# A change to a kernel

A Trainium2 kernel in Tile for eight cores. Each change is traced through the code before it is run; then its result is given, and at the end why.

## The inputs

From the reference program:

~~~python
D_MODEL = 1024
BATCH = 1
SEQ = 512
DEPTH = 1
CONV_DIM = 512
CONV_WIDTH = 3
N_HEADS = 16
N_KV_HEADS = 4
HEAD_DIM = 64
GROUP = N_HEADS // N_KV_HEADS
CMP_LEN = 32
CMP_STRIDE = 16
CMP_HIDDEN = 256
SEL_LEN = 64
SEL_TOP = 16
WINDOW = 512
Q_BLOCK = 64
N_NSA_BRANCHES = 3
D_FF = -(-8 * D_MODEL // (3 * 256)) * 256
EPS = 1e-6
Q_COLS = N_HEADS * HEAD_DIM
KV_COLS = N_KV_HEADS * HEAD_DIM
IN_SIZES = (CONV_DIM, CONV_DIM, CONV_DIM, Q_COLS,
            KV_COLS, KV_COLS, KV_COLS, KV_COLS, KV_COLS, KV_COLS,
            N_NSA_BRANCHES * N_HEADS, D_MODEL, D_MODEL)
IN_COLS = sum(IN_SIZES)
kernel_name = "hybrid_shortconv_nsa_gated_merge"
_drawn_inputs = setup_float32
def setup_float32(seed: int = 0) -> dict:
    key = jax.random.key(0)
    ks = jax.random.split(key, 20)
    L = DEPTH
    nrm = lambda k, shape, fan_in: jax.random.normal(k, shape, jnp.float32) * (fan_in ** -0.5)
    gain = lambda k, shape: 1.0 + 0.05 * jax.random.normal(k, shape, jnp.float32)
    return {
        "x": jax.random.normal(ks[0], (BATCH, SEQ, D_MODEL), jnp.float32),
        "w_in": nrm(ks[1], (L, D_MODEL, IN_COLS), D_MODEL),
        "conv_w": nrm(ks[2], (L, CONV_WIDTH, CONV_DIM), CONV_WIDTH),
        "w_conv_out": nrm(ks[3], (L, CONV_DIM, D_MODEL), CONV_DIM),
        "cmp_pos_k": 0.1 * jax.random.normal(ks[4], (L, CMP_LEN, HEAD_DIM), jnp.float32),
        "cmp_w1_k": nrm(ks[5], (L, CMP_LEN * HEAD_DIM, CMP_HIDDEN), CMP_LEN * HEAD_DIM),
        "cmp_w2_k": nrm(ks[6], (L, CMP_HIDDEN, HEAD_DIM), CMP_HIDDEN),
        "cmp_pos_v": 0.1 * jax.random.normal(ks[7], (L, CMP_LEN, HEAD_DIM), jnp.float32),
        "cmp_w1_v": nrm(ks[8], (L, CMP_LEN * HEAD_DIM, CMP_HIDDEN), CMP_LEN * HEAD_DIM),
        "cmp_w2_v": nrm(ks[9], (L, CMP_HIDDEN, HEAD_DIM), CMP_HIDDEN),
        "w_attn_out": nrm(ks[10], (L, Q_COLS, D_MODEL), Q_COLS),
        "w_o": nrm(ks[11], (L, D_MODEL, D_MODEL), D_MODEL),
        "g_mix": gain(ks[12], (L, D_MODEL)),
        "g_ffn": gain(ks[13], (L, D_MODEL)),
        "w_gate": nrm(ks[14], (L, D_MODEL, D_FF), D_MODEL),
        "w_up": nrm(ks[15], (L, D_MODEL, D_FF), D_MODEL),
        "w_down": nrm(ks[16], (L, D_FF, D_MODEL), D_FF),
        "g_final": gain(ks[17], (D_MODEL,)),
    }
def setup_float32(seed=0):
    import zlib
    import numpy as np
    out = dict(_drawn_inputs(seed))
    spreads = {}
    factors = {'cmp_pos_k': 32.685, 'cmp_pos_v': 3.527}
    for name, (base, spread) in spreads.items():
        noise = np.random.default_rng([zlib.crc32(name.encode()), seed]).standard_normal(out[name].shape)
        drawn = base * np.exp(spread * noise) if base else spread * noise
        out[name] = __import__('jax').numpy.asarray(drawn.astype(out[name].dtype))
    for name, factor in factors.items():
        out[name] = (out[name] * factor).astype(out[name].dtype)
    return out
def setup_inputs():
    return {k: jnp.asarray(v).astype(jnp.bfloat16) for k, v in setup_float32(0).items()}
~~~

## The kernel

This version passes the check below.

~~~python
from concourse import mybir
import concourse.bass as bass
from concourse.libnrt import PhysicalAddress, get_dma_mask_from_physical, logical_to_physical_core_id
from concourse.masks import make_identity, make_causal_mask
ACT = mybir.ActivationFunctionType
ALU = mybir.AluOpType
AX = mybir.AxisListType
BF = mybir.dt.bfloat16
F32 = mybir.dt.float32
I32 = mybir.dt.int32
ALL8 = ("core_a", "core_b", "hbm")
G8 = [list(range(8))]
EPS = 1e-6
NEG = -1.0e30
def input_shard_spec():
    return {
        "w_gate": (None, None, ALL8),
        "w_up": (None, None, ALL8),
        "w_down": (None, ALL8, None),
    }
def kernel(tc, ins, outs):
    nc = tc.nc
    out = outs[0]
    x = ins["x"]
    win = ins["w_in"]
    PE, DVE, SC, GP, SP = nc.tensor, nc.vector, nc.scalar, nc.gpsimd, nc.sync
    pid = nc.partition_id()
    kvh = pid // 2
    with tc.sbuf_pool(name="cst", bufs=1) as C, tc.sbuf_pool(name="wk", bufs=2) as W, \
            tc.sbuf_pool(name="tiny", bufs=4) as T, \
            tc.psum_pool(name="p2", bufs=2) as P, tc.psum_pool(name="p1", bufs=1) as P1:
        def bank(tag, shape=(128, 512), dt=F32):
            return (P if tag in ("pp", "s", "st") else P1).tile(list(shape), dt, name="b_" + tag, tag=tag)
        side = pid % 2
        gm = C.tile([8, 128], BF, name="gm")
        gf = C.tile([8, 128], BF, name="gf")
        pos = C.tile([16, 128], BF, name="pos")
        xtt = C.tile([128, 4, 1024], BF, name="xtt", tag="xt")
        xt = [xtt[:, t, :] for t in range(4)]
        def wload(dst, start, n):
            SP.dma_start(out=dst, in_=win[0, :, bass.ds(start, n)].rearrange("(k p) f -> p k f", p=128))
        wq = C.tile([128, 8, 128], BF, name="wq", tag="x_a")
        wkk = C.tile([128, 8, 128], BF, name="wkk", tag="x_b")
        wvg = C.tile([128, 8, 134], BF, name="wvg")
        wg48 = C.tile([128, 8, 48], BF, name="wg48")
        wxc = C.tile([128, 8, 128], BF, name="wxc", tag="x_c")
        wbh = C.tile([128, 8, 128], BF, name="wbh")
        wgc = C.tile([128, 8, 128], BF, name="wgc", tag="x_e")
        wga = C.tile([128, 8, 128], BF, name="wga", tag="x_f")
        w1 = C.tile([128, 16, 256], BF, name="w1", tag="w1")
        w2 = C.tile([128, 2, 64], BF, name="w2")
        for t in range(3):
            SP.dma_start(out=xt[t], in_=x[0, 128 * t:128 * (t + 1), :])
        xn = C.tile([128, 512], BF, name="xn")
        rr0 = C.tile([128, 64], F32, name="rr0")
        R = C.tile([128, 8, 64], F32, name="R")
        cw = C.tile([128, 3], BF, name="cw")
        wco = C.tile([128, 4, 1024], BF, name="wco")
        sel = C.tile([128, 16], BF, name="sel")
        wao = C.tile([128, 8, 1024], BF, name="wao")
        wo = C.tile([128, 8, 1024], BF, name="wo")
        wg = C.tile([128, 8, 352], BF, name="wg")
        wu = C.tile([128, 8, 352], BF, name="wu")
        wd = C.tile([128, 3, 1024], BF, name="wd")
        gfin = C.tile([128, 256], BF, name="gfin")
        idn = C.tile([128, 128], BF, name="idn")
        warm = C.tile([128, 1], F32, name="warm")
        epst = C.tile([128, 1], F32, name="epst")
        onesf = C.tile([128, 128], F32, name="onesf")
        onesb = C.tile([128, 128], BF, name="onesb")
        one1 = C.tile([1, 1], F32, name="one1")
        cm = C.tile([128, 128], BF, name="cm")
        kaug = [C.tile([128, 512], BF, name=f"kaug{b}") for b in range(2)]
        qaug = [C.tile([128, 512], BF, name=f"qaug{h}") for h in range(2)]
        vaug = C.tile([128, 2, 4, 65], BF, name="vaug")
        mc = C.tile([128, 4, 32], F32, name="mc")
        vcb = C.tile([64, 128], BF, name="vcb")
        upad = C.tile([128, 258], BF, name="upad")
        quad = C.tile([128, 4, 32], F32, name="quad")
        def periodic(ap, period, value):
            GP.memset(ap, 0.0)
            for o in range(0, 128, period):
                GP.affine_select(out=ap, in_=ap, compare_op=ALU.not_equal, fill=value, base=-o,
                                 pattern=[[0, n] for n in ap.shape[1:-1]] + [[-1, period]], channel_multiplier=1)
        gmT = C.tile([128, 8], F32, name="gmT")
        gfT = C.tile([128, 8], F32, name="gfT")
        posT = C.tile([128, 16], BF, name="posT")
        snd = C.tile([64, 96], BF, name="snd")
        KV = C.tile([64, 8, 96], BF, name="KV")
        nT = C.tile([128, 8, 512], BF, name="nT", tag="big0")
        oT = C.tile([128, 8, 64], BF, name="oT")
        bcv = C.tile([64, 8, 64], BF, name="bcv")
        Gc = C.tile([128, 8, 64], BF, name="Gc")
        Ga = C.tile([128, 8, 64], BF, name="Ga")
        oA = C.tile([128, 8, 64], BF, name="oA")
        bA = C.tile([64, 8, 64], BF, name="bA")
        GcA = C.tile([128, 8, 64], BF, name="GcA")
        GaA = C.tile([128, 8, 64], BF, name="GaA")
        perm = lambda ap: ap.rearrange("p (t s a) -> p t s a", t=4, s=8)
        own = lambda ap: ap.rearrange("p s (t a) -> p t s a", t=4)
        def behind(tiles, ap):
            for t in tiles:
                DVE.tensor_copy(t, ap)
        with tc.manual_schedule(engines={mybir.EngineType.PE, mybir.EngineType.DVE, mybir.EngineType.Activation, mybir.EngineType.Pool, mybir.EngineType.SP}):
            with tc.collective(replica_groups=G8, shared_outs=[bA[:], GcA[:], oA[:], GaA[:], R[:], KV[:]], sems=6) as cc:
                DVE.memset(epst[:], EPS)
                SC.activation(warm[:], epst[:], ACT.Sqrt)
                SC.dma_start(out=gm[:], in_=ins["g_mix"][0, :].rearrange("(k p) -> k p", p=128))
                SC.dma_start(out=xt[3], in_=x[0, 384:512, :])
                apid = nc.scalar.partition_id()
                SC.dma_start(out=xn[:], in_=x[0, bass.ds(apid * 64, 64), :].rearrange("r (h f) -> (r h) f", h=2))
                for kh in range(2):
                    for o, c in enumerate((3072, 3584)):
                        SP.dma_start(out=wkk[:, 4 * kh:4 * kh + 4, 64 * o:64 * o + 64], in_=win[0, 512 * kh:512 * kh + 512, bass.ds(c + kvh * 64, 64)].rearrange("(k p) f -> p k f", p=128))
                wload(wq[:], 1536 + pid * 128, 128)
                wload(wxc[:, :, 0:64], 2560 + side * 256 + kvh * 64, 64)
                wload(wxc[:, :, 64:128], 512 + pid * 64, 64)
                dumb = C.tile([128, 128], BF, name="dumb")
                DVE.memset(dumb[:], 0.0)
                DVE.memset(onesf[:], 1.0 / 1024)
                DVE.memset(onesb[:], 1.0 / 1024)
                DVE.memset(one1[:], 1.0)
                for b in range(2):
                    DVE.memset(qaug[b][64:128, :], 0.0)
                    DVE.memset(kaug[b][64:128, :], 0.0)
                DVE.memset(vaug[:], 1.0)
                make_identity(nc, idn[:])
                for b in range(2):
                    GP.affine_select(out=kaug[b][64:66, :], in_=kaug[b][64:66, :], compare_op=ALU.not_equal, fill=1.0,
                                     base=-b, pattern=[[0, 512]], channel_multiplier=1)
                make_causal_mask(nc, cm[:], mask_val=NEG)
                GP.memset(upad[0:64, 0:2], 0.0)
                GP.memset(vcb[:], 0.0)
                GP.memset(mc[:], 0.0)
                GP.affine_select(out=mc[:], in_=mc[:], compare_op=ALU.is_ge, fill=NEG, base=-31, pattern=[[128, 4], [-16, 32]], channel_multiplier=1)
                dum = bank("o")
                def spin(n):
                    for _ in range(n):
                        PE.matmul(dum[:, 0:128], lhsT=dumb[:], rhs=dumb[:], start=True, stop=True)
                spin(18)
                pg = bank("m", (128, 64), BF)
                PE.transpose(pg[:, 0:8], gm[:], idn[0:8, 0:8])
                DVE.tensor_copy(gmT[:], pg[:, 0:8])
                jk2 = C.tile([128, 512], BF, name="jk2")
                jkn = C.tile([128, 512], BF, name="jkn")
                ssn = C.tile([128, 1], F32, name="ssn")
                two = C.tile([128, 64], F32, name="two")
                DVE.tensor_reduce(two[:], idn[:].rearrange("p (r h) -> p r h", h=2), axis=AX.X, op=ALU.add)
                DVE.tensor_scalar(two[:], two[:], 1.0 / 1024, None, op0=ALU.mult)
                pss = bank("m", (128, 68))
                for n, t in enumerate((0, 1, 3, 2)):
                    pt = [bank("pp", (128, 5, 128), BF), bank("s", (128, 3, 128), BF)]
                    for k in (0, 5, 1, 6, 2, 7, 3, 4):
                        PE.transpose(pt[k // 5][:, k % 5, :], xt[t][:, 128 * k:128 * k + 128], idn[:])
                    if n == 3:
                        SC.activation(jkn[:], xn[:], ACT.Square, accum_out=ssn[:])
                    for k in range(5, 8):
                        SC.activation(nT[:, k, 128 * t:128 * t + 128], pt[1][:, k - 5, :], ACT.Copy, scale=gmT[:, k:k + 1])
                    for a, b in ((0, 2), (2, 5)) if n == 3 else ((0, 5),):
                        DVE.tensor_tensor(nT[:, a:b, 128 * t:128 * t + 128], pt[0][:, a:b], gmT[:, a:b].unsqueeze(2).to_broadcast([128, b - a, 128]), op=ALU.mult)
                    if n in (1, 2):
                        spin((0, 4, 2)[n])
                def proj(w, m):
                    ps = bank("pp")
                    for k in range(8):
                        PE.matmul(ps[0:m, :], lhsT=w[:, k, :], rhs=nT[:, k, :], start=(k == 0), stop=(k == 7))
                    return ps
                def mul(out, a, b):
                    DVE.tensor_tensor(out, a, b, op=ALU.mult)
                Rn = R[:].rearrange("p r i -> p (r i)")
                PE.matmul(pss[:, 0:64], lhsT=ssn[:].to_broadcast([128, 128]), rhs=two[:], start=True, stop=True)
                SC.activation(rr0[:], pss[:, 0:64], ACT.Sqrt, bias=epst[:])
                pkk = bank("pp")
                for k in range(8):
                    PE.matmul(pkk[:], lhsT=wkk[:, k, :], rhs=nT[:, k, :], start=(k == 0), stop=(k == 7))
                DVE.reciprocal(rr0[:], rr0[:])
                inc = cc.remote_dma_broadcast_einops(R[:], rr0[:], remote_sem=cc.sems[4], repeat="R p f -> S p R f")
                cc.wait_inc(cc.sems[4], inc, acquire=[R[:]])
                behind((wvg[0:1, 0, 0:1],), rr0[0:1, 0:1])
                SC.activation(warm[:], epst[:], ACT.Exp)
                wload(wvg[:, :, 0:64], 3328 + kvh * 64, 64)
                wload(wvg[:, :, 64:128], 3840 + kvh * 64, 64)
                wload(wg48[:], 4096, 48)
                SP.dma_start(out=gf[:], in_=ins["g_ffn"][0, :].rearrange("(k p) -> k p", p=128))
                wload(wbh[:, :, 0:64], 0 + pid * 64, 64)
                wload(wbh[:, :, 64:128], 1024 + pid * 64, 64)
                for arm in tc.SwitchCoreId([mybir.EngineType.SP]):
                    n = "kv"[arm.logical % 2]
                    SP.dma_start(out=pos[:], in_=ins[f"cmp_pos_{n}"][0].rearrange("(j p) d -> j (p d)", p=2))
                    SP.dma_start(out=w1[:], in_=ins[f"cmp_w1_{n}"][0].rearrange("(j q) f -> q j f", q=128))
                    SP.dma_start(out=w2[:], in_=ins[f"cmp_w2_{n}"][0].rearrange("(j q) f -> q j f", q=128))
                with nc.allow_non_contiguous_dma(reason="192 values"):
                    for o in range(2):
                        SP.dma_start(out=cw[64 * o:64 * o + 64, :], in_=ins["conv_w"][0, :, bass.ds(pid * 64, 64)].rearrange("k c -> c k"))
                wload(wga[:], 5168 + pid * 128, 128)
                wload(wgc[:], 4144 + pid * 128, 128)
                SP.dma_start(out=wco[:], in_=ins["w_conv_out"][0].rearrange("(r p) f -> p r f", p=128))
                def load_wao(a, b):
                    SP.dma_start(out=wao[:, a:b, :], in_=ins["w_attn_out"][0, 128 * a:128 * b, :].rearrange("(r p) f -> p r f", p=128))
                def load_wo(a, b):
                    SP.dma_start(out=wo[:, a:b, :], in_=ins["w_o"][0, 128 * a:128 * b, :].rearrange("(r p) f -> p r f", p=128))
                load_wao(0, 5)
                mul(kaug[0][0:64, :], pkk[0:64, :], Rn[0:64, :])
                mul(kaug[1][0:64, :], pkk[64:128, :], Rn[64:128, :])
                pq = proj(wq, 128)
                mul(qaug[0][0:64, :], pq[0:64, :], Rn[0:64, :])
                mul(qaug[1][0:64, :], pq[64:128, :], Rn[64:128, :])
                rv = C.tile([128, 4], F32, name="rv")
                rh = C.tile([128, 4], F32, name="rh")
                rd = C.tile([128, 4, 128], F32, name="rd", tag="f0")
                GP.tensor_tensor(rd[:], R[:].rearrange("p (t s) i -> p t (s i)", s=2), idn[:].unsqueeze(1).to_broadcast([128, 4, 128]), op=ALU.mult)
                DVE.tensor_copy(wvg[:, :, 128:134].rearrange("p k (b h) -> p k b h", h=2),
                                wg48[:].rearrange("p k (b h) -> p k b h", h=16)[:, :, :, bass.ds(2 * pid, 2)])
                R2 = C.tile([128, 512], F32, name="R2")
                GP.tensor_tensor(R2[64:128, :], Rn[64:128, :], Rn[64:128, :], op=ALU.mult)
                periodic(quad[:], 32, 1.0 / 1024)
                same = C.tile([16, 4, 16], F32, name="same")
                GP.memset(same[:], 0.0)
                GP.affine_select(out=same[:], in_=same[:], compare_op=ALU.not_equal, fill=1.0, base=0, pattern=[[0, 4], [-1, 16]], channel_multiplier=1)
                blk = C.tile([128, 16, 32], BF, name="blk")
                gat = C.tile([128, 4, 6], F32, name="gat")
                negm = [C.tile([128, 4, 2], BF, name=f"negm{h}") for h in range(2)]
                osum = C.tile([128, 4, 128], F32, name="osum")
                osb = C.tile([128, 4, 128], BF, name="osb")
                obc = C.tile([128, 4, 2, 64], F32, name="obc")
                kcm = C.tile([64, 32], BF, name="kcm")
                ge = C.tile([128, 2, 32], BF, name="ge")
                z = C.tile([128, 2, 32], F32, name="z")
                pce = C.tile([128, 4, 2, 32], BF, name="pce")
                ic = C.tile([128, 4, 2], F32, name="ic")
                cs = C.tile([128, 512], BF, name="cs")
                def stage_xc():
                    ps = bank("o")
                    for k in range(8):
                        PE.matmul(ps[:], lhsT=wxc[:, k, :], rhs=nT[:, k, :], start=(k == 0), stop=(k == 7))
                        yield
                    yield
                    yield
                    cvt = C.tile([64, 512], BF, name="cvt")
                    mul(cvt[:], ps[0:64, :], Rn[0:64, :])
                    SC.copy(cs[64:128, :], ps[64:128, :])
                    for p in range(2):
                        for jj in range(2):
                            ap = cvt[:, 16 * jj:16 * jj + 496].rearrange("d (n j p) -> d j n p", j=8, p=2)[:, :, :, p]
                            (GP.tensor_copy if p else SC.copy)(blk[64 * p:64 * p + 64, 8 * jj:8 * jj + 8, 0:31], ap)
                    GP.tensor_tensor(c2[64:128, :], cs[64:128, :], R2[64:128, :], op=ALU.mult)
                def stage_v():
                    for t2 in range(2):
                        pv = bank("mo"[t2], (128, 2, 134))
                        for t in range(2):
                            for k in range(8):
                                tt = 2 * t2 + t
                                PE.matmul(pv[:, t, :], lhsT=nT[:, k, 128 * tt:128 * tt + 128], rhs=wvg[:, k, :], start=(k == 0), stop=(k == 7))
                                if k % 4 == 3:
                                    yield
                        for t in range(2):
                            tt = 2 * t2 + t
                            SC.activation(vaug[:, :, tt, 0:64], pv[:, t, 0:128].rearrange("p (b d) -> p b d", b=2), ACT.Copy, scale=rv[:, tt:tt + 1])
                            SC.activation(gat[:, tt, :], pv[:, t, 128:134], ACT.Tanh, scale=rh[:, tt:tt + 1])
                cwf = C.tile([128, 3], F32, name="cwf")
                cv = C.tile([128, 256], F32, name="cv")
                bA2 = C.tile([128, 4, 64], BF, name="bA2")
                bs = C.tile([128, 256], BF, name="bs")
                c2 = C.tile([128, 512], F32, name="c2")
                def stage_h():
                    ph = bank("pp")
                    for k in range(8):
                        PE.matmul(ph[:], lhsT=wbh[:, k, :], rhs=nT[:, k, :], start=(k == 0), stop=(k == 7))
                        if k == 2:
                            DVE.tensor_scalar(gat[:], gat[:], 0.5, 0.5, op0=ALU.mult, op1=ALU.add)
                            DVE.tensor_copy(sel[:], idn[:, bass.ds(pid * 16, 16)])
                        yield
                    mul(upad[0:64, 2:258], ph[64:128, 0:256], c2[64:128, 0:256])
                    mul(upad[64:128, :], ph[64:128, 254:512], c2[64:128, 254:512])
                    for o in range(2):
                        mul(bs[64 * o:64 * o + 64, :], ph[0:64, 256 * o:256 * o + 256], Rn[0:64, 256 * o:256 * o + 256])
                def stage_taps():
                    DVE.tensor_scalar(cv[:], upad[:, 0:256], cwf[:, 0:1], None, op0=ALU.mult)
                    for k in (1, 2):
                        DVE.scalar_tensor_tensor(cv[:], in0=upad[:, k:k + 256], scalar=cwf[:, k:k + 1], in1=cv[:], op0=ALU.mult, op1=ALU.add)
                    for _ in range(4):
                        yield
                    for o in range(2):
                        hs = slice(64 * o, 64 * o + 64)
                        tp = lambda ap: ap.rearrange("p (t s a) -> p t s a", t=2, s=8)
                        GP.tensor_tensor(own(bcv[:])[:, 2 * o:2 * o + 2], tp(cv[hs]), tp(bs[hs]), op=ALU.mult)
                    swap(0, bA, bcv)
                    GP.tensor_copy(wo[0:1, 4, 0:1], bcv[0:1, 0, 0:1])
                    load_wo(4, 8)
                def stage_yconv():
                    for c in range(8):
                        for r in range(4):
                            PE.matmul(yc[:, c, :], lhsT=wco[:, r, 128 * c:128 * c + 128], rhs=bA2[:, r, :], start=(r == 0), stop=(r == 3))
                        if c % 2:
                            yield
                def stage_gate(w, dst, i, far, late):
                    ps = bank("pp")
                    for k in range(8):
                        PE.matmul(ps[:], lhsT=w[:, k, :], rhs=nT[:, k, :], start=(k == 0), stop=(k == 7))
                        yield
                    tg = W.tile([128, 512], F32, name="tg")
                    if dst is Ga:
                        SC.copy(tg[:], ps[:])
                        for _ in range(late):
                            yield
                        GP.tensor_tensor(tg[:], tg[:], Rn, op=ALU.mult)
                    else:
                        mul(tg[:], ps[:], Rn)
                        for _ in range(late):
                            yield
                    SC.activation(tg[:], tg[:], ACT.Tanh, scale=0.5)
                    yield
                    (DVE if dst is Gc else GP).tensor_scalar(own(dst[:]), perm(tg[:]), 0.5, 0.5, op0=ALU.mult, op1=ALU.add)
                    swap(i, far, dst)
                def stage_pos():
                    pg2 = bank("pp", (128, 64), BF)
                    PE.transpose(pg2[:, 0:8], gf[:], idn[0:8, 0:8])
                    PE.transpose(pg2[:, 32:48], pos[:], idn[0:16, 0:16])
                    DVE.tensor_copy(gfT[:], pg2[:, 0:8])
                    DVE.tensor_copy(posT[:], pg2[:, 32:48])
                    GP.tensor_copy(blk[:, :, 31:32], posT[:].unsqueeze(2))
                    GP.tensor_copy(cwf[:], cw[:])
                    yield
                def stage_hid():
                    pc = bank("m", (128, 2, 32))
                    for hc in range(2):
                        for j in range(16):
                            PE.matmul(pc[:, hc, :], lhsT=w1[:, j, 128 * hc:128 * hc + 128], rhs=blk[:, j, :], start=(j == 0), stop=(j == 15))
                            if j % 8 == 7:
                                yield
                    pcb = T.tile([128, 2], F32, name="pcb")
                    DVE.tensor_copy(pcb[:], pc[:, :, 31])
                    DVE.tensor_tensor(z[:], pc[:], pcb[:].unsqueeze(2).to_broadcast([128, 2, 32]), op=ALU.add)
                def stage_gelu():
                    z2 = C.tile([128, 2, 32], F32, name="z2")
                    mul(z2[:], z[:], z[:])
                    DVE.tensor_scalar(z2[:], z2[:], 0.044715, 1.0, op0=ALU.mult, op1=ALU.add)
                    mul(z2[:], z2[:], z[:])
                    for _ in range(4):
                        yield
                    th = C.tile([128, 2, 32], F32, name="th")
                    SC.activation(th[:], z2[:], ACT.Tanh, scale=0.7978845608028654)
                    yield
                    DVE.scalar_tensor_tensor(ge[:], in0=th[:], scalar=1.0, in1=z[:], op0=ALU.add, op1=ALU.mult)
                    yield
                    yield
                    pk = bank("m", (64, 96))
                    for hc in range(2):
                        PE.matmul(pk[:, 0:32], lhsT=w2[:, hc, :], rhs=ge[:, hc, :], start=(hc == 0), stop=(hc == 1))
                    for d in range(2):
                        for hc in range(2):
                            PE.matmul(pk[32 * d:32 * d + 32, 32:96], lhsT=ge[:, hc, :], rhs=w2[:, hc, :], start=(hc == 0), stop=(hc == 1))
                    SC.activation(snd[:], pk[:], ACT.Copy, scale=0.5)
                    inc = cc.remote_dma_broadcast_einops(KV[:], snd[:], remote_sem=cc.sems[5], repeat="R p f -> S p R f")
                    cc.wait_inc(cc.sems[5], inc, acquire=[KV[:]])
                    GP.tensor_copy(wao[0:1, 5, 0:1], snd[0:1, 0:1])
                    load_wao(5, 8)
                    load_wo(0, 4)
                    for _ in range(3):
                        yield
                    DVE.tensor_copy(kcm[:], KV[:, bass.ds(2 * kvh, 1), 0:32].rearrange("p o f -> p (o f)"))
                    for d in range(2):
                        GP.tensor_copy(vcb[32 * d:32 * d + 32, 64 * d:64 * d + 64], KV[32 * d:32 * d + 32, bass.ds(2 * kvh + 1, 1), 32:96].rearrange("p o f -> p (o f)"))
                    yield
                    yield
                def stage_cscore():
                    sc = bank("o", (128, 4, 2, 32))
                    for t in range(4):
                        for h in range(2):
                            PE.matmul(sc[:, t, h, :], lhsT=qaug[h][0:64, 128 * t:128 * t + 128], rhs=kcm[:], start=True, stop=True)
                    sm = C.tile([128, 4, 2, 32], F32, name="sm")
                    DVE.tensor_tensor(sm[:], sc[:], mc[:].unsqueeze(2).to_broadcast([128, 4, 2, 32]), op=ALU.add)
                    mx = C.tile([128, 4, 2], F32, name="mxc")
                    DVE.tensor_reduce(mx[:], sm[:], axis=AX.X, op=ALU.max)
                    DVE.tensor_scalar(mx[:], mx[:], -1.0e20, None, op0=ALU.max)
                    DVE.tensor_tensor(sm[:], sm[:], mx[:].unsqueeze(3).to_broadcast([128, 4, 2, 32]), op=ALU.subtract)
                    yield
                    yield
                    yield
                    SC.activation(pce[:], sm[:], ACT.Exp, scale=0.125)
                    yield
                    yield
                    pct = bank("m", (64, 512), BF)
                    for t in range(4):
                        PE.transpose(pct[:, 128 * t:128 * t + 128], pce[:, t].rearrange("p h n -> p (h n)"), idn[:])
                    dc = C.tile([128, 4, 2], F32, name="dc")
                    DVE.tensor_reduce(dc[:], pce[:], axis=AX.X, op=ALU.add)
                    DVE.tensor_scalar(ic[:], dc[:], 1e-30, None, op0=ALU.max)
                    DVE.reciprocal(ic[:], ic[:])
                    mul(ic[:], ic[:], gat[:, :, 0:2])
                    yield
                    pcs = C.tile([64, 512], BF, name="pcs")
                    SC.copy(pcs[:], pct[:])
                    yield
                    yield
                    oc = bank("o", (128, 4, 2, 64))
                    for t in range(4):
                        PE.matmul(oc[:, t].rearrange("p h d -> p (h d)"), lhsT=pcs[:, 128 * t:128 * t + 128], rhs=vcb[:], start=True, stop=True)
                    yield
                    mul(obc[:], oc[:], ic[:].unsqueeze(3).to_broadcast([128, 4, 2, 64]))
                def both(a, b):
                    live = [iter(a), iter(b)]
                    while live:
                        for g in list(live):
                            try:
                                next(g)
                            except StopIteration:
                                live.remove(g)
                                continue
                            yield
                def chain(*gs):
                    for g in gs:
                        yield from g
                def splice(g, n, h):
                    g = iter(g)
                    for _ in range(n):
                        next(g)
                        yield
                    yield from h
                    yield from g
                def row_max(h, nf, hook=None):
                    mt = T.tile([128, 4, 2], F32, name="mt")
                    for t in range(4):
                        n = 128 * (t + 1)
                        nb = 2 if t < 2 else 1
                        for b0 in range(0, 2, nb):
                            s = bank("s", (128, nb, 512 // nb))
                            for bi in range(nb):
                                PE.matmul(s[:, bi, 0:n], lhsT=qaug[h][:, n - 128:n], rhs=kaug[b0 + bi][:, 0:n], start=True, stop=False)
                                PE.matmul(s[:, bi, n - 128:n], lhsT=idn[:], rhs=cm[:], start=False, stop=True)
                            DVE.tensor_reduce(mt[:, t, b0:b0 + nb], s[:, :, 0:n], axis=AX.X, op=ALU.max)
                            fill(nf + (h == 0 and t < 2))
                        if t == 1 and hook:
                            hook()
                    DVE.tensor_scalar(negm[h][:], mt[:], -1.0, None, op0=ALU.mult)
                def put_max(h):
                    nm = bank("s", (66, 512), BF)
                    for t in range(4):
                        PE.transpose(nm[64:66, 128 * t:128 * t + 128], negm[h][:, t, :], idn[:])
                    SC.copy(qaug[h][64:66, :], nm[64:66, :])
                def scores(h, b, fills, hook=None):
                    pts = []
                    for j in range(4):
                        st = bank("st")
                        n = 512 - 128 * j
                        PE.matmul(st[:, 0:n], lhsT=kaug[b][:, 128 * j:128 * j + 128], rhs=qaug[h][:, 128 * j:512], start=True, stop=True)
                        pt = W.tile([128, 512], BF, name=f"pt{j}")
                        SC.activation(pt[:, 0:n], st[:, 0:n], ACT.Exp, scale=0.125)
                        GP.affine_select(out=pt[:, 0:128], in_=pt[:, 0:128], compare_op=ALU.is_ge, fill=0.0, base=0, pattern=[[1, 128]], channel_multiplier=-1)
                        pts.append(pt)
                        fill(fills[j])
                        if j == 1 and hook:
                            hook()
                    return pts
                def weigh(h, b, pts):
                    o = bank("s", (128, 4, 65))
                    for t in range(4):
                        for j in range(t + 1):
                            PE.matmul(o[:, t, :], lhsT=pts[j][:, 128 * (t - j):128 * (t - j) + 128], rhs=vaug[:, b, j, :], start=(j == 0), stop=(j == t))
                    ir = T.tile([128, 4], F32, name="ir")
                    DVE.reciprocal(ir[:], o[:, :, 64])
                    mul(ir[:], ir[:], gat[:, :, 2 * (b + 1) + h])
                    irb = ir[:].unsqueeze(2).to_broadcast([128, 4, 64])
                    hsl = slice(64 * h, 64 * h + 64)
                    if h and b:
                        for t in range(4):
                            DVE.scalar_tensor_tensor(osb[:, t, hsl], in0=o[:, t, 0:64], scalar=ir[:, t:t + 1], in1=osum[:, t, hsl], op0=ALU.mult, op1=ALU.add)
                    elif b == 0:
                        mul(osum[:, :, hsl], o[:, :, 0:64], irb)
                    else:
                        ob = W.tile([128, 4, 64], F32, name="ob")
                        mul(ob[:], o[:, :, 0:64], irb)
                        DVE.tensor_tensor(osum[:, :, hsl], osum[:, :, hsl], ob[:], op=ALU.add)
                def swap(i, d, s):
                    inc = cc.remote_dma_broadcast_einops(d[:], s[:], remote_sem=cc.sems[i], rearrange="R p S f -> S p R f")
                    cc.wait_inc(cc.sems[i], inc, acquire=[d[:]])
                ga = stage_gate(wga, Ga, 3, GaA, 9)
                gc = stage_gate(wgc, Gc, 1, GcA, 1)
                comp = chain(stage_hid(), stage_gelu(), stage_cscore())
                vg = stage_v()
                work = chain(stage_xc(), (next(vg) for _ in range(4)), stage_pos(),
                             both(chain(vg, stage_h(), both((next(ga) for _ in range(18)), stage_taps()), (next(gc) for _ in range(6))), comp))
                def fill(n):
                    for _ in range(n):
                        next(work, None)
                def partial():
                    weigh(1, 0, p10)
                fill(8)
                for t in range(4):
                    SC.activation(jk2[:, 0:128], rd[:, t], ACT.Copy, accum_out=rv[:, t:t + 1])
                SC.activation(rh[:], rv[:], ACT.Copy, scale=0.5)
                row_max(0, 1)
                row_max(1, 2, lambda: put_max(0))
                p00 = scores(0, 0, (3, 3, 2, 2))
                put_max(1)
                p01 = scores(0, 1, (3, 3, 2, 2), lambda: weigh(0, 0, p00))
                p10 = scores(1, 0, (3, 3, 2, 2), lambda: weigh(0, 1, p01))
                p11 = scores(1, 1, (3, 3, 2, 0), partial)
                for _ in comp:
                    pass
                DVE.tensor_tensor(osum[:, :, 64:128], osum[:, :, 64:128], obc[:, :, 1, :], op=ALU.add)
                GP.tensor_tensor(osb[:, :, 0:64], osum[:, :, 0:64], obc[:, :, 0, :], op=ALU.add)
                fill(2)
                bA_pairs = bA[:].rearrange("p (j o) f -> p j o f", o=2)
                for o in range(2):
                    SC.copy(bA2[64 * o:64 * o + 64], bA_pairs[:, :, o])
                weigh(1, 1, p11)
                fill(100)
                pot = bank("m", (128, 512), BF)
                for t in range(4):
                    PE.transpose(pot[:, 128 * t:128 * t + 128], osb[:, t, :], idn[:])
                next(gc)
                next(gc)
                DVE.tensor_copy(own(oT[:]), perm(pot[:]))
                swap(2, oA, oT)
                for _ in ga:
                    pass
                for _ in gc:
                    pass
                behind((wg[0:1, 0, 0:1],), Gc[0:1, 0, 0:1])
                SP.dma_start(out=wg[:], in_=ins["w_gate"][0].rearrange("(k p) f -> p k f", p=128))
                yc = bank("pp", (128, 8, 64))
                m1 = C.tile([128, 8, 64], F32, name="m1", tag="x_a")
                work = stage_yconv()
                fill(100)
                SC.activation(warm[:], epst[:], ACT.Sqrt)
                cols = ((0, 1), (1, 3), (3, 5), (5, 8))
                phT = [bank(tag, (128, b - a, 64)) for tag, (a, b) in zip(("m", "o", "st", "st"), cols)]
                for p, (a, b) in zip(phT, cols):
                    for c in range(a, b):
                        for t in range(4):
                            PE.matmul(p[:, c - a, 16 * t:16 * t + 16], lhsT=xt[t][:, 128 * c:128 * c + 128], rhs=sel[:], start=(c == a and t == 0), stop=False)
            mix = C.tile([128, 8, 64], BF, name="mix")
            m2 = C.tile([128, 8, 64], F32, name="m2", tag="x_b")
            for ch in range(4):
                ya = bank("s", (128, 2, 64))
                cs = slice(2 * ch, 2 * ch + 2)
                for c in range(2):
                    for r in range(8):
                        col = 128 * (2 * ch + c)
                        PE.matmul(ya[:, c, :], lhsT=wao[:, r, col:col + 128], rhs=oA[:, r, :], start=(r == 0), stop=(r == 7))
                mul(m2[:, cs, :], ya[:], GaA[:, cs, :])
                if ch == 1:
                    for hf in range(2):
                        hs = slice(4 * hf, 4 * hf + 4)
                        mul(m1[:, hs, :], yc[:, hs], GcA[:, hs, :])
                    GP.tensor_tensor(mix[:, 0:4, :], m1[:, 0:4, :], m2[:, 0:4, :], op=ALU.add)
            DVE.tensor_tensor(mix[:, 4:8, :], m1[:, 4:8, :], m2[:, 4:8, :], op=ALU.add)
            def out_proj(i, k0, k1):
                a, b = cols[i]
                for c in range(a, b):
                    for k in range(k0, k1):
                        PE.matmul(phT[i][:, c - a, :], lhsT=wo[:, k, 128 * c:128 * c + 128], rhs=mix[:, k, :], start=False, stop=(k == 7 and c == b - 1))
            for i, k0, k1 in ((0, 0, 8), (1, 0, 8), (2, 0, 8), (3, 0, 8)):
                out_proj(i, k0, k1)
            gh = [C.tile([128, b - a, 64], BF, name=f"gh{i}") for i, (a, b) in enumerate(cols)]
            N2 = [C.tile([128, b - a, 8, 64], BF, name=f"N2{i}", tag=("w1", "N2b", "N2c", "N2d")[i]) for i, (a, b) in enumerate(cols)]
            rr = C.tile([128, 64], F32, name="rr")
            RR = C.tile([128, 8, 64], F32, name="RR", tag="x_c")
            rtok = C.tile([128, 4], F32, name="rtok")
            r16 = C.tile([16, 4], F32, name="r16")
            rsel = C.tile([16, 4, 16], F32, name="rsel")
            hT = [C.tile([128, 8, 64], BF, name=f"hT{i}") for i in range(2)]
            sqT = C.tile([128, 8, 64], BF, name="sqT")
            for i, (a, b) in enumerate(cols):
                mul(gh[i][:], phT[i][:], gfT[:, a:b].unsqueeze(2).to_broadcast([128, b - a, 64]))
                SC.activation(sqT[:, a:b], phT[i][:], ACT.Square)
            for i, (a, b) in enumerate(cols):
                SC.copy(hT[0][:, a:b], phT[i][:])
                DVE.tensor_tensor(hT[1][:, a:b], phT[i][:], hT[0][:, a:b], op=ALU.subtract)
            behind((wu[0:1, 0, 0:1], wd[0:1, 0, 0:1], wd[0:1, 2, 0:1], gfin[0:1, 0:1]), gh[3][0:1, 0, 0:1])
            SP.dma_start(out=wu[:], in_=ins["w_up"][0].rearrange("(k p) f -> p k f", p=128))
            SP.dma_start(out=wd[:, 0:2, :], in_=ins["w_down"][0, 0:256, :].rearrange("(k p) f -> p k f", p=128))
            SP.dma_start(out=wd[0:96, 2, :], in_=ins["w_down"][0, 256:352, :])
            for fq in range(4):
                SP.dma_start(out=gfin[32 * fq:32 * fq + 32, :], in_=ins["g_final"][256 * fq:256 * fq + 256].partition_broadcast(32))
            act = C.tile([128, 3, 512], BF, name="act")
            Dtt = C.tile([128, 4, 1024], BF, name="Dtt", tag="xt")
            RS = C.tile([128, 4, 1024], BF, name="RS")
            FA = C.tile([128, 4, 1024], BF, name="FA", tag="big0")
            FO = [C.tile([128, 256], BF, name=f"FO{i}") for i in range(4)]
            gps = {}
            gtag = ("s", "s", "pp", "m", "o", "st")
            ms = (128, 128, 96)
            def gate_up(i, j, g):
                w = wu if g else wg
                a, b = cols[i]
                if i == 0:
                    gps[j, g] = bank(gtag[3 * g + j])
                for k in range(a, b):
                    PE.matmul(gps[j, g][0:ms[j], :], lhsT=w[:, k, 128 * j:128 * j + ms[j]],
                              rhs=N2[i][:, k - a].rearrange("p r i -> p (r i)"), start=(k == 0), stop=(k == 7))
            with tc.collective(replica_groups=G8, shared_outs=[n[:] for n in N2] + [RR[:], rtok[:]], sems=6) as cc:
                for i in range(4):
                    i0 = cc.remote_dma_broadcast_einops(N2[i][:], gh[i][:], remote_sem=cc.sems[i], repeat="R p c f -> S p c R f")
                    cc.wait_inc(cc.sems[i], i0, acquire=[N2[i][:]])
                for j in range(3):
                    gate_up(0, j, 0)
                pss = bank("pp", (128, 64))
                for c in range(8):
                    PE.matmul(pss[:], lhsT=onesb[:], rhs=sqT[:, c, :], start=(c == 0), stop=(c == 7))
                SC.activation(rr[:], pss[:], ACT.Sqrt, bias=epst[:])
                DVE.reciprocal(rr[:], rr[:])
                SC.activation(warm[:], rr[:, 0:1], ACT.Silu)
                DVE.tensor_tensor(rsel[:], rr[0:16].rearrange("p (t a) -> p t a", t=4), same[:], op=ALU.mult)
                DVE.tensor_reduce(r16[:], rsel[:], axis=AX.X, op=ALU.add)
                i2 = cc.remote_dma_broadcast_einops(RR[:], rr[:], remote_sem=cc.sems[5], repeat="R p f -> S p R f")
                cc.wait_inc(cc.sems[5], i2, acquire=[RR[:]])
                i3 = cc.remote_dma_broadcast_einops(rtok[:], r16[:], remote_sem=cc.sems[4], repeat="R a t -> S (R a) t")
                cc.wait_inc(cc.sems[4], i3, acquire=[rtok[:]])
                for i in (1, 2):
                    for j in range(3):
                        gate_up(i, j, 0)
            msum = C.tile([128, 2, 32], BF, name="msum")
            DVE.memset(msum[:], 0.0)
            with nc.allow_low_precision("sums of one 1 and seven 0"):
                for t in range(2):
                    DVE.tensor_reduce(msum[:, t, 16 * t:16 * t + 16], idn[:].rearrange("p (r a) -> p a r", r=8), axis=AX.X, op=ALU.add)
            GP.memset(FA[:], 0.0)
            pr = lambda ap: ap.rearrange("p (s t a) -> p s t a", s=8, t=4)
            sgs = []
            for j in range(3):
                m = ms[j]
                gate_up(3, j, 0)
                sg = C.tile([128, 512], F32, name=f"sg{j}")
                mul(sg[0:m, :], gps[j, 0][0:m, :], RR[0:m].rearrange("p r i -> p (r i)"))
                SC.activation(sg[0:m, :], sg[0:m, :], ACT.Silu)
                sgs.append(sg)
            for j in range(3):
                m = ms[j]
                for i in range(4):
                    gate_up(i, j, 1)
                mul(act[0:m, j, :].rearrange("p (t s a) -> p s t a", t=4, s=8), pr(sgs[j][0:m, :]), pr(gps[j, 1][0:m, :]))
            SC.activation(warm[:], epst[:], ACT.Sqrt)
            psf = [None] * 4
            def residual(p):
                psf[p] = bank(("pp", "pp", "st", "st")[p], (128, 256))
                i0 = 32 * (p // 2)
                for half in range(2):
                    for i in range(2):
                        for fq in range(4):
                            PE.matmul(psf[p][32 * fq:32 * fq + 32, 128 * half:128 * half + 128], lhsT=hT[i][:, 2 * fq + half, i0:i0 + 32], rhs=idn[:],
                                      start=(i == 0 and half == 0), stop=False)
            def down(t, tags, js, hook=None):
                for hf in range(2):
                    if hf and hook:
                        hook()
                    if js[0] == 0:
                        pd[t, hf] = bank(tags[hf])
                    for j in js:
                        PE.matmul(pd[t, hf][:], lhsT=act[0:ms[j], j, 128 * t:128 * t + 128], rhs=wd[0:ms[j], j, 512 * hf:512 * hf + 512], start=(j == 0), stop=(j == 2))
            def keep(t, hf):
                dst = Dtt[:, t, 512 * hf:512 * hf + 512]
                r = rtok[:, t:t + 1]
                if hf:
                    SC.activation(dst, pd[t, hf][:], ACT.Copy, scale=r)
                else:
                    DVE.tensor_scalar(dst, pd[t, hf][:], r, None, op0=ALU.mult)
            orr = out[0].rearrange("(t q) f -> q t f", q=128)
            def total(p):
                for fq in range(4):
                    PE.matmul(psf[p][32 * fq:32 * fq + 32, :], lhsT=msum[:, p % 2, :], rhs=RS[:, p, 256 * fq:256 * fq + 256], start=False, stop=True)
                ssf = T.tile([128, 1], F32, name="ssf")
                SC.activation(jk2[:, 0:256], psf[p][:], ACT.Square, accum_out=ssf[:])
                return ssf
            def gain(p):
                gs = W.tile([128, 256], F32, name="gs")
                mul(gs[:], psf[p][:], gfin[:])
                return gs
            def norm(p, ssf, gs):
                psr = bank("m", (128, 1))
                PE.matmul(psr[:], lhsT=quad[:].rearrange("p c i -> p (c i)"), rhs=ssf[:], start=True, stop=True)
                rf = T.tile([128, 1], F32, name="rf")
                SC.activation(rf[:], psr[:], ACT.Sqrt, bias=epst[:])
                DVE.reciprocal(rf[:], rf[:])
                DVE.tensor_scalar(FO[p][:], gs[:], rf[:], None, op0=ALU.mult)
            pd = {}
            with tc.collective(replica_groups=G8, shared_outs=[RS[:], FA[:]], sems=8) as cc:
                def spread(p):
                    i0 = cc.remote_dma_broadcast_einops(RS[:, p:p + 1], Dtt[:, p:p + 1], remote_sem=cc.sems[p], rearrange="R (S a) t f -> S (R a) t f")
                    cc.wait_inc(cc.sems[p], i0, acquire=[RS[:, p:p + 1]])
                def gather(ps):
                    for arm in tc.SwitchCoreId([mybir.EngineType.Pool]):
                        me = arm.logical % 8
                        phys = [logical_to_physical_core_id(arm.logical - me + r, arm.node_id_4 & 1, trn_type="TRN2") for r in range(8)]
                        masks = [get_dma_mask_from_physical(c, phys[0]) for c in phys]
                        pa = PhysicalAddress.from_phys(phys[0])
                        for p in ps:
                            cc.remote_dma_fused([bass.RemoteDMATransfer(dma_engine_mask=masks[me], pieces=[
                                ([FO[p][32 * fq + 16 * (p % 2):32 * fq + 16 * (p % 2) + 16, :]],
                                 [bass.Dst(FA[16 * me:16 * me + 16, p, 256 * fq:256 * fq + 256], rid=pa.rid, pnc=pa.pnc, write_sem=cc.sems[4 + p].sem)])
                                for fq in range(4)])])
                            if me == 0:
                                cc.wait_inc(cc.sems[4 + p], sum(bin(m).count("1") for m in masks), acquire=[FA[:, p:p + 1]])
                residual(0)
                residual(1)
                for t, tags in enumerate((("s", "s"), ("st", "st"), ("m", "o"))):
                    down(t, tags, (0, 1, 2))
                    keep(t, 0)
                    keep(t, 1)
                    spread(t)
                s0 = total(0)
                g0 = gain(0)
                def between():
                    keep(3, 0)
                    norm(0, s0, g0)
                down(3, ("s", "s"), (0, 1, 2), between)
                keep(3, 1)
                spread(3)
                residual(2)
                s1 = total(1)
                residual(3)
                norm(1, s1, gain(1))
                for p in (2, 3):
                    norm(p, total(p), gain(p))
                gather((0, 1, 2, 3))
            late = C.tile([1, 16], BF, name="late")
            for arm in tc.SwitchCoreId([mybir.EngineType.SP]):
                if arm.logical % 8 == 0:
                    for p in range(4):
                        SP.dma_start(out=orr[:, p:p + 1, :], in_=FA[:, p:p + 1])
                        if p == 1:
                            SP.dma_start(out=late[:], in_=FO[3][0:1, 0:16])
~~~

## The check

Each version is built for the chip and then run in the instruction-level simulator with its race detector on. The run must end, and the outputs must be finite and agree with the reference within bounds. A version can fail by a data race, a semaphore race, a deadlock, NaN or inf, wrong values, a read of memory that it has not written, or a refusal by the build. The simulator fills memory that was never written with NaN and refuses most reads of bytes that still belong to an earlier tile. Tile gives a tile its slot at its first write; tiles of one tag take their slots in the order in which the code first writes them, while other ready work may be reordered; a deadlock over slots is found when the kernel is built.

## Change 1, to the kernel above

~~~diff
--- before.py
+++ after.py
@@ -520,7 +520,7 @@
                 behind((wg[0:1, 0, 0:1],), Gc[0:1, 0, 0:1])
                 SP.dma_start(out=wg[:], in_=ins["w_gate"][0].rearrange("(k p) f -> p k f", p=128))
                 yc = bank("pp", (128, 8, 64))
-                m1 = C.tile([128, 8, 64], F32, name="m1", tag="x_a")
+                m1 = C.tile([128, 8, 64], BF, name="m1", tag="x_a")
                 work = stage_yconv()
                 fill(100)
                 SC.activation(warm[:], epst[:], ACT.Sqrt)
@@ -531,7 +531,7 @@
                         for t in range(4):
                             PE.matmul(p[:, c - a, 16 * t:16 * t + 16], lhsT=xt[t][:, 128 * c:128 * c + 128], rhs=sel[:], start=(c == a and t == 0), stop=False)
             mix = C.tile([128, 8, 64], BF, name="mix")
-            m2 = C.tile([128, 8, 64], F32, name="m2", tag="x_b")
+            m2 = C.tile([128, 8, 64], BF, name="m2", tag="x_b")
             for ch in range(4):
                 ya = bank("s", (128, 2, 64))
                 cs = slice(2 * ch, 2 * ch + 2)
@@ -541,17 +541,16 @@
                         PE.matmul(ya[:, c, :], lhsT=wao[:, r, col:col + 128], rhs=oA[:, r, :], start=(r == 0), stop=(r == 7))
                 mul(m2[:, cs, :], ya[:], GaA[:, cs, :])
                 if ch == 1:
-                    for hf in range(2):
-                        hs = slice(4 * hf, 4 * hf + 4)
-                        mul(m1[:, hs, :], yc[:, hs], GcA[:, hs, :])
-                    GP.tensor_tensor(mix[:, 0:4, :], m1[:, 0:4, :], m2[:, 0:4, :], op=ALU.add)
+                    GP.tensor_tensor(m1[:, 4:8, :], yc[:, 4:8], GcA[:, 4:8, :], op=ALU.mult)
+                    mul(m1[:, 0:4, :], yc[:, 0:4], GcA[:, 0:4, :])
+                    DVE.tensor_tensor(mix[:, 0:4, :], m1[:, 0:4, :], m2[:, 0:4, :], op=ALU.add)
             DVE.tensor_tensor(mix[:, 4:8, :], m1[:, 4:8, :], m2[:, 4:8, :], op=ALU.add)
             def out_proj(i, k0, k1):
                 a, b = cols[i]
                 for c in range(a, b):
                     for k in range(k0, k1):
                         PE.matmul(phT[i][:, c - a, :], lhsT=wo[:, k, 128 * c:128 * c + 128], rhs=mix[:, k, :], start=False, stop=(k == 7 and c == b - 1))
-            for i, k0, k1 in ((0, 0, 8), (1, 0, 8), (2, 0, 8), (3, 0, 8)):
+            for i, k0, k1 in ((0, 0, 4), (1, 0, 4), (2, 0, 4), (0, 4, 8), (1, 4, 8), (2, 4, 8), (3, 0, 8)):
                 out_proj(i, k0, k1)
             gh = [C.tile([128, b - a, 64], BF, name=f"gh{i}") for i, (a, b) in enumerate(cols)]
             N2 = [C.tile([128, b - a, 8, 64], BF, name=f"N2{i}", tag=("w1", "N2b", "N2c", "N2d")[i]) for i, (a, b) in enumerate(cols)]
~~~

### Trace

1. The hunks, in order.
 - Hunk 1: `m1` goes from F32 to BF, tag `x_a`, pool `C` (bufs=1), shape [128, 8, 64]; 2048 bytes per partition become 1024.
 - Hunk 2: `m2` goes from F32 to BF, tag `x_b`, same shape.
 - Hunk 3: in the `ch == 1` branch the loop over `hf` with two `mul` calls on DVE goes. In its place stand `GP.tensor_tensor(m1[:, 4:8, :], yc[:, 4:8], GcA[:, 4:8, :], op=ALU.mult)` on Pool and one `mul` for columns 0:4 on DVE. The sum into `mix[:, 0:4, :]` moves from GP to DVE.
 - Hunk 4: the `out_proj` calls are split: (0,0,4), (1,0,4), (2,0,4), (0,4,8), (1,4,8), (2,4,8), (3,0,8), writing banks `phT[0..3]`.

2. Hunk 1, the slot. Tag `x_a` first holds `wq` = [128, 8, 128] BF, 2048 bytes per partition. The slot is sized to the largest tile of its tag, so `m1` at 1024 bytes leaves it at 2048 and no address moves. Does the first write of `m1` come after the last read of `wq`? `wq` is read by `proj(wq, 128)` inside the first manual schedule, and `m1` is written after that block ends, under Tile's own tracking. The slot wait is therefore Tile's.

3. Hunk 2, the slot. `x_b` holds `wkk`, [128, 8, 128] BF, 2048 bytes; `m2` is 1024. `wkk` is read by the eight `pkk` matmuls. The first write of `m2` is `mul(m2[:, cs, :], ya[:], GaA[:, cs, :])` at ch = 0, long after them in the code.

4. Precision of the bf16 terms. Is rounding `m1` and `m2` a risk to the values? Their sum already goes into `mix`, which is BF, and each product is rounded once more to 8 bits of mantissa. The error stays of the size of the one `mix` already carries. An elementwise multiply or add with a bf16 output is not a reduction, so no low-precision accumulation check is engaged by these lines; the one `allow_low_precision` in the kernel wraps a `tensor_reduce`.

5. Hunk 3, operands of the new Pool instruction, one at a time.
 - Output: `m1[:, 4:8, :]`, from pool `C = tc.sbuf_pool(name="cst", bufs=1)`; SBUF, 256 BF elements per partition.
 - Second input: `GcA[:, 4:8, :]`, also of `C`; SBUF, BF.
 - First input: `yc[:, 4:8]`, with `yc = bank("pp", (128, 8, 64))`. The helper reads `(P if tag in ("pp", "s", "st") else P1).tile(...)`, and `P` is `tc.psum_pool(name="p2", bufs=2)`. With dt=F32 the tile is 8 * 64 * 4 = 2048 bytes per partition, one whole PSUM bank. `stage_yconv` writes it with `PE.matmul(yc[:, c, :], ...)`, and TensorE writes only to PSUM, which agrees.
 So a GpSimd `tensor_tensor` is given a PSUM operand.

6. Question: can `yc` here be some SBUF copy under the same name? `yc` is assigned once, at `yc = bank("pp", (128, 8, 64))`. No line copies it to SBUF, and the surviving `mul(m1[:, 0:4, :], yc[:, 0:4], GcA[:, 0:4, :])` reads the same tile on DVE. The name `GP` is bound by `PE, DVE, SC, GP, SP = nc.tensor, nc.vector, nc.scalar, nc.gpsimd, nc.sync`, so it is Pool and not an engine-agnostic form that could be routed elsewhere.

7. Is the access legal? The Trainium skill, under "PSUM — Partial Sum Buffer", gives GpSimd neither a read nor a write of PSUM, and says that any GpSimd op with a PSUM operand fails the compiler's verifier. Do other Pool instructions in this kernel read PSUM, which would cast doubt on that? `stage_gate` for `Ga` first does `SC.copy(tg[:], ps[:])` and only then `GP.tensor_tensor(tg[:], tg[:], Rn, op=ALU.mult)`. In `stage_xc`, `cs` and `cvt` are filled in SBUF from `ps` before `GP.tensor_tensor(c2[64:128, :], cs[64:128, :], ...)` and the `GP.tensor_copy` reads. `GP.tensor_copy(blk[:, :, 31:32], posT[:].unsqueeze(2))` reads `posT`, an SBUF copy of `pg2`. Every Pool read goes through SBUF; the changed line is the only one that does not. It is executed once, at `ch == 1`, on every core and unconditionally, so the fault does not depend on a schedule.

8. The rest of hunk 3. `DVE.tensor_tensor(mix[:, 0:4, :], m1[:, 0:4, :], m2[:, 0:4, :], op=ALU.add)`: three SBUF operands, all starting at partition 0. `m1[:, 0:4]` is written by the line before; `m2[:, 0:4]` is written at ch = 0 (columns 0:2) and ch = 1 (columns 2:4). After the loop, `mix[:, 4:8, :]` reads `m1[:, 4:8]` from Pool and `m2[:, 4:8]` from ch = 2 and 3. This code is outside the manual schedule, so Tile places the waits between Pool and DVE. Nothing is read unwritten under those names.

9. Hunk 4, coverage. For i = 0, 1, 2, k runs 0..3 and later 4..7; for i = 3, 0..7 at once. Each column gets all eight k, the same set as before.
 Accumulation: each bank is opened by the `sel` matmul with `start=(c == a and t == 0)`, and every `out_proj` matmul has `start=False`.
 - i = 0 (column 0, tag `m`): 4 + 4 matmuls; the stop is at k = 7 of the second call.
 - i = 2 (columns 3, 4, tag `st`): first call c = 3, 4 with k 0..3 and no stop; second call c = 3 with k 4..7, then c = 4, stopping at k = 7, since b - 1 = 4.
 - i = 3 (columns 5, 6, 7): as before.
 Do interleaved groups clear each other's bits? `phT[0]`, `phT[1]` and the two `st` slots are four live tiles, each in its own bank, and no further start is issued in any of them. The written bits of columns 0:64 and up were set by the residual matmuls, so each pass adds.

10. Dependence of the halves. The first-half calls read `mix[:, 0..3, :]`, the second `mix[:, 4..7, :]`; both are written in the code before `out_proj` is called. The order of the partial sums changes by fp32 rounding only.

11. Weighing. Hunks 1, 2 and 4 close, as does the move of the first `mix` sum to DVE. What remains is the Pool multiply with `yc[:, 4:8]` in PSUM: certain, on every core, and met when the instruction is built or verified, before any simulation could show a race or a value. The forecast is that the build refuses the kernel for an operand that its engine cannot reach.

Verdict before the run: the build refuses it (chance of passing: 2 in 100).

### Result

The version was refused by the build.

~~~text
ValueError: I-2497 (InstTensorTensor): ins[0], tensor 'b_pp_2388', is in PSUM, which the Pool engine (nc.gpsimd) cannot read or write, and the compiler refuses it. Issue this instruction on nc.vector or nc.scalar, or give it a tensor in SBUF
~~~

## Trying a fix

Steps 5 and 7 of the trace found this fault. The message's `ins[0]`, tensor `b_pp_2388`, is `yc[:, 4:8]`, made by `bank("pp", (128, 8, 64))`, in the new `GP.tensor_tensor` at `ch == 1`. A repair can give that multiply an engine with PSUM access; DVE already multiplies the other half.

~~~diff
--- before.py
+++ after.py
@@ -542,5 +542,5 @@
                 mul(m2[:, cs, :], ya[:], GaA[:, cs, :])
                 if ch == 1:
-                    GP.tensor_tensor(m1[:, 4:8, :], yc[:, 4:8], GcA[:, 4:8, :], op=ALU.mult)
+                    mul(m1[:, 4:8, :], yc[:, 4:8], GcA[:, 4:8, :])
                     mul(m1[:, 0:4, :], yc[:, 0:4], GcA[:, 0:4, :])
                     DVE.tensor_tensor(mix[:, 0:4, :], m1[:, 0:4, :], m2[:, 0:4, :], op=ALU.add)
~~~

With `mul` the product of `yc[:, 4:8]` runs on DVE, which may read one PSUM input, and `GcA` stays in SBUF. No other Pool line reads a bank. No tile, slot or semaphore is added. The risk left is what the refusal hid: the bf16 rounding of `m1` and `m2`, and the split `out_proj` passes, whose four banks are each opened once and whose stops still come last. Both look harmless, so a pass is likely. Chance of passing: 92 in 100.

The patched version passed the check.

The run confirms that the operand was the only fault this check could find; the patched version was not run on a chip. The patch cures the fault. It gives up the Pool multiply and keeps the rest of the change. An SBUF copy of `yc[:, 4:8]` by `SC.copy`, as `stage_gate` makes of `ps`, would keep the multiply on Pool. No hunk was tested alone.

## Why change 1 failed

The rule that decides is that Pool can neither read nor write PSUM; the Trainium skill says so in its page on PSUM. In the kernel before the change both halves of this product ran as `mul`, a DVE instruction, which may take one tensor input from PSUM. The engine choice was the protection.

On a chip. The build refuses this version, so no program exists and nothing reaches a chip.

The trace in hindsight. The forecast was right. Steps 5 to 7 decided it: they followed `yc` to a PSUM bank and `GP` to `nc.gpsimd`, and contrasted the Pool reads that go through SBUF copies. Steps 2 and 8 are false in one point: they place the first write of `m1` and the `mix` lines after or outside the manual schedule. By their indentation these lines are still inside `with tc.manual_schedule(...)`, and only the first `tc.collective` block has ended there. The reason those steps give for Tile's waits therefore falls, but the forecast does not rest on it. Step 10 is false where it says that the order of the partial sums changes: every element of `phT` still takes the `sel` product first and then k = 0 to 7 in that order, so hunk 4 changes only how the matmuls of different columns interleave and brings no new rounding. The refusal alone says nothing of the bf16 `m1` and `m2` or of the split `out_proj`; the patched version keeps them, which settles those doubts together for this check.

To carry over. When an instruction is given to GpSimd, trace each operand, the output included, to the pool that allocated it; if one is a tile from a PSUM pool, put the instruction on VectorE or ScalarE, or, for an input, have one of them copy the tile to SBUF first.
